# A change to a kernel

A Trainium2 kernel in raw Bass. Each change is traced through the code before it is run; then its result is given, and at the end why.

## The inputs

From the reference program:

~~~python
D_MODEL = 1024
BATCH = 1
SEQ = 256
DEPTH = 1
DEC_BATCH = 8
DEC_SEQ = 1
PAST_LEN = 2048
PAGE_SIZE = 128
BRANCH_W = D_MODEL // 2
SWA_HEAD_DIM = 64
SWA_HEADS = BRANCH_W // SWA_HEAD_DIM
SWA_KV_HEADS = 2
WINDOW = 128
SWA_BLOCK = 128
GDN_HEAD_DIM = 128
GDN_HEADS = BRANCH_W // GDN_HEAD_DIM
CONV_WIDTH = 4
GDN_CHUNK = 64
MEM_LEN = 256
MEM_HEADS = 4
MEM_HEAD_DIM = BRANCH_W // MEM_HEADS
N_BRANCH = 3
N_EXPERTS = 32
TOP_K = 4
D_FF = D_MODEL
SWIGLU_LIMIT = 7.0
SWIGLU_ALPHA = 1.702
MOE_BLOCK = 128
EPS = 1e-6
SWA_Q_W = SWA_HEADS * SWA_HEAD_DIM
SWA_KV_W = SWA_KV_HEADS * SWA_HEAD_DIM
GDN_W = GDN_HEADS * GDN_HEAD_DIM
GDN_CONV_W = 3 * GDN_W
MEM_W = MEM_HEADS * MEM_HEAD_DIM
GATE_W = N_BRANCH * D_MODEL
IN_SPLITS = (SWA_Q_W, SWA_KV_W, SWA_KV_W, GDN_W, GDN_W, GDN_W, GDN_W, GDN_HEADS, GDN_HEADS, MEM_W, GATE_W)
IN_WIDTH = sum(IN_SPLITS)
IN_OFFSETS = tuple(int(o) for o in np.cumsum(IN_SPLITS)[:-1])
kernel_name = 'hybrid_swa_gdn_mem_moe_step'
~~~

The reference program's inputs, by name, type and shape:

~~~text
x_prompt: float32 [1, 256, 1024]
x_sample: float32 [8, 1, 1024]
cache_swa_k: float32 [1, 8, 128, 2, 64]
cache_swa_v: float32 [1, 8, 128, 2, 64]
state_gdn: float32 [1, 8, 4, 128, 128]
state_conv: float32 [1, 8, 3, 1536]
cache_mem_k: float32 [1, 8, 256, 4, 128]
cache_mem_v: float32 [1, 8, 256, 4, 128]
mem_prompt: float32 [1, 256, 1024]
ln1_gain: float32 [1, 1024]
w_in: float32 [1, 1024, 6408]
q_norm_swa: float32 [1, 64]
k_norm_swa: float32 [1, 64]
swa_sinks: float32 [1, 8]
conv_w: float32 [1, 4, 1536]
a_log: float32 [1, 4]
dt_bias: float32 [1, 4]
gdn_norm: float32 [1, 128]
q_norm_mem: float32 [1, 128]
k_norm_mem: float32 [1, 128]
mem_norm: float32 [1, 1024]
w_mem_kv: float32 [1, 1024, 1024]
w_branch: float32 [1, 3, 512, 1024]
w_out: float32 [1, 1024, 1024]
ln2_gain: float32 [1, 1024]
w_router: float32 [1, 1024, 32]
b_router: float32 [1, 32]
w_mlp1: float32 [1, 32, 1024, 2048]
b_mlp1: float32 [1, 32, 2048]
w_mlp2: float32 [1, 32, 1024, 1024]
b_mlp2: float32 [1, 32, 1024]
~~~

## The kernel

This version passes the check below. Parts that the changes do not touch are left out, as marked.

~~~python
from contextlib import ExitStack
import concourse.bass as bass
from concourse import mybir
F32 = mybir.dt.float32
BF16 = mybir.dt.bfloat16
I32 = mybir.dt.int32
U32 = mybir.dt.uint32
ALU = mybir.AluOpType
ACT = mybir.ActivationFunctionType
AX = mybir.AxisListType.X
P = 128
D = 1024
KD = D // P
NP_TOK = 256
NB = 8
T = NP_TOK + NB
EPS = 1e-6
NEG = -1e30
HD_S, H_S, KV_S, WIN = 64, 8, 2, 128
HD_G, H_G = 128, 4
HD_M, H_M, MEM = 128, 4, 256
N_EXP, TOP_K = 32, 4
LIMIT, ALPHA = 7.0, 1.702
SLOTS, SLOT = 12, 2048
PRE_SLOTS = 8
BLK = 64
EXTRA = 16
N_ITEM = N_EXP + EXTRA + 2
N_BLK = -(-T // BLK)
CONV_FLAT = 3 + NP_TOK + 4 * NB
OFF_Z, OFF_AB, OFF_QM, OFF_GATE = 2304, 2816, 2824, 3336
BRANCHES = (0, 1, 2)
TOK = [(0, P), (P, P), (2 * P, NB)]
INVERSE = [
# ... lines 35 to 56 left out
INV_COPIES = sum(step[3][0] == "copy" for step in INVERSE)
def inverse_out(s, c):
    copies = sum(step[3][0] == "copy" for step in INVERSE[:s])
    if INVERSE[s][3][0] == "copy":
        return ("inv_act", copies + 1) if c else ("inv", 2 * s - copies + 1)
    return "inv", 2 * s - copies + 1 + c
CHAINS = {
# ... lines 64 to 93 left out
PRIMED = ("put", "y_evac")
def build_layer(nc, A, O):
    with ExitStack() as ctx:
        build_program(nc, ctx, A, O)
def build_program(nc, ctx, A, O):
    sems, signalled = {}, {}
    where = {name: (chain, i) for chain, steps in CHAINS.items() for i, (name, _) in enumerate(steps)}
    def handle(name):
        if name not in sems:
            sems[name] = ctx.enter_context(nc.semaphore(name))
        return sems[name]
    def sem(name):
        if name not in where:
            return handle(name)
        chain, i = where[name]
        signalled[name] = signalled.get(name, 0) + 1
        for before_it, count in CHAINS[chain][:i]:
            assert signalled.get(before_it, 0) == count, (name, before_it)
        assert signalled[name] <= CHAINS[chain][i][1], name
        return handle(chain)
    def at(name, n):
        if name not in where:
            return handle(name), n + (name in PRIMED)
        chain, i = where[name]
        return handle(chain), sum(count for _, count in CHAINS[chain][:i]) + n
    made = {}
    def link(eng, name, ins):
        made[name] = made.get(name, 0) + 1
        ins.then_inc(sem(name), 1)
        eng.wait_ge(*at(name, made[name]))
    ring = ctx.enter_context(nc.sbuf_tensor("ring", [P, SLOTS, SLOT], F32))
    ARENA = 28632
    arena = ctx.enter_context(nc.sbuf_tensor("arena", [P, ARENA], F32))
    top = [0]
    def take(n):
        top[0] += n
        assert top[0] <= ARENA, top[0]
        return arena[:, top[0] - n:top[0]]
    def cols(region, a, n):
        return region[:, a:a + n]
    def grid(v, n):
        return v.rearrange("p (k n) -> p k n", n=n)
    ident, ones, tri_strict = take(P), take(P), take(P)
# ... lines 137 to 154 left out
    xT, hT = grid(xT_flat, T), grid(hT_flat, T)
# ... lines 156 to 170 left out
    G = grid(G_flat, T)
# ... lines 172 to 195 left out
    B = [ctx.enter_context(nc.psum_tensor(f"bank{i}", [P, 512], F32)) for i in range(8)]
    LN1, LN2, LNM, C_GDN, C_QM, C_QS, C_KS, C_CONV = 0, 8, 16, 24, 25, 26, 27, 28
    w_in, w_mkv, w_br, w_out = A["w_in"][0], A["w_mem_kv"][0], A["w_branch"][0], A["w_out"][0]
    def columns(w, a):
        return [(0, SLOT, 256, w[:, a:a + 256].rearrange("(k p) n -> p k n", p=P))]
    pieces = [columns(w_in, OFF_QM + 256 * i) for i in range(2)]
    PC_MKV = len(pieces)
    pieces += [columns(w_mkv, 256 * i) for i in range(4)]
    PC_IN = len(pieces)
    pieces += [columns(w_in, 256 * i) for i in range(OFF_Z // 256)]
    N_PROJ = len(pieces)
    PC_LATE = {}
    def late_pieces(first, end):
        for i in range(first, end):
            PC_LATE[i] = len(pieces)
            pieces.append(columns(w_in, OFF_Z + 256 * i if i < 2 else OFF_GATE + 256 * (i - 2)))
    late_pieces(0, 8)
    PC_SWA = len(pieces)
# ... lines 214 to 216 left out
    PC_STATE = len(pieces)
# ... lines 218 to 220 left out
    PC_BR = {}
    def branch_pieces(n):
        PC_BR[n] = len(pieces)
        v = w_br[n].rearrange("(c p) d -> p c d", p=P)
        return [[(0, SLOT, 512, v[:, :, 512 * i:512 * i + 512])] for i in range(2)]
    pieces += branch_pieces(BRANCHES[0])
    mk, mv = (A[name][0].rearrange("b (c m) h d -> m (b c) (h d)", m=P) for name in ("cache_mem_k", "cache_mem_v"))
    PC_MK = len(pieces)
    pieces += [[(0, SLOT, 512, mk[:, 4 * i:4 * i + 4, :])] for i in range(4)]
    pieces += branch_pieces(BRANCHES[1])
    PC_MV = len(pieces)
    pieces += [[(0, SLOT, 512, mv[:, 4 * i:4 * i + 4, :])] for i in range(4)]
    pieces += branch_pieces(BRANCHES[2])
    PC_OUT = len(pieces)
    pieces += [columns(w_out, 256 * i) for i in range(4)]
    N_PRE = len(pieces)
    ODD_FREE = [("o_ready", 1), ("ms_q", 1), ("o_ready", 1), ("ms_o_ps", 8)]
# ... lines 238 to 251 left out
    def slot(i):
        return ring[:, i % PRE_SLOTS, :]
    def has_landed(eng, i):
        eng.wait_ge(landed[i % PRE_SLOTS], landed_at[i])
    odd_landed = [sem(f"odd_landed{q}") for q in range(4)]
    odd_first_landed = sem("odd_first_landed")
    def first_slot(p):
        return (N_PRE + p) % PRE_SLOTS
    def first_landed(eng, pair, u, p):
        s = first_slot(p)
        if p == 0:
            if u:
                eng.wait_ge(odd_first_landed, (pair + 1) * 16)
            else:
                eng.wait_ge(landed[s], (pair + 1) * 16 + landed_pre[s])
        elif p % 2 == 0:
            eng.wait_ge(landed[s], (pair * 2 + (u + 1)) * 16 + landed_pre[s])
    def first_piece(u, p):
        if u and p < 2:
            return odd_first_home[:, SLOT * p:SLOT * p + SLOT]
        return ring[:, first_slot(p), :]
    def second_landed(eng, pair, u, q):
        eng.wait_ge(odd_landed[q] if u else landed[PRE_SLOTS + q], (pair + 1) * 16)
    def second_piece(u, q):
        return odd_home[q] if u else ring[:, PRE_SLOTS + q, :]
    OB = [(B[5], B[6], B[7]), (B[0], B[1], B[2])]
    LATE_BANKS = [2, 3, 0, 1, 3, 4, 5, 7, 6, 7, 6, 7, 0, 1, 6, 7, 6] + [1 + (n + 1) % 2 for n in range(17, 23)] + [7, 3, 3, 3, 3]
    n_store = [0]
    MEM_BANKS = (5, 7, 2, 3)
    HN = [4, 5, 8, 4]
    HN_BASE = [0, 4, 9, 17]
# ... lines 283 to 317 left out
    OUTER_BANKS = [4, 5, 6, 7, 0, 1, 2, 4]
# ... lines 319 to 354 left out
    def tmp(place, n):
        used_tmp[place] += n
        return arena[:, used_tmp[place] - n:used_tmp[place]]
# ... lines 358 to 364 left out
    put = tmp(1, T)
    assert used_tmp[0] <= at_cv + 3072 and used_tmp[1] <= at_cv
    used_cols = [0]
    def moe(n):
        used_cols[0] += n
        assert used_cols[0] <= at_homes - at_mem
        return cols(region_mem, used_cols[0] - n, n)
# ... lines 372 to 379 left out
    def bc(v, n):
        return v.unsqueeze(len(v.shape)).broadcast_to([*v.shape, n])
    def mid(v, n):
        return v.unsqueeze(1).broadcast_to([v.shape[0], n, v.shape[1]])
    @block.sync
    def _(sp):
# ... lines 386 to 395 left out
        def load_first(e, u, p):
            s = first_slot(p)
            home = odd_first_home if u and p == 0 else ring[:, s:s + 2, :].rearrange("p s n -> p (s n)")
            sp.dma_start(home, w1[bass.ds(e, 1), p // 2, :, :].rearrange("e p n -> p (e n)")).then_inc(
                odd_first_landed if u and p == 0 else landed[s], 16)
        def load_second(e, u, q):
            sp.dma_start(second_piece(u, q), w2[bass.ds(e, 1), 2 * (q % 2) + q // 2, :, :].rearrange("e p n -> p (e n)")).then_inc(
                odd_landed[q] if u else landed[PRE_SLOTS + q], 16)
        def first_start(e, item, u):
            sp.wait_ge(*at("mm1", item * 8 - 16 + 2))
            load_first(e, u, 0)
        def first_rest(e, item, u):
            for p in range(2, 8, 2):
                sp.wait_ge(*at("mm1", item * 8 - 8 + (p + 2)))
                load_first(e, u, p)
        def second_matrix(e, item, u):
            for q in range(4):
                sp.wait_ge(*at("mm2", item * 4 - 8 + (q + 1)))
                load_second(e, u, q)
# ... lines 415 to 432 left out
        AHEAD = 4
# ... lines 434 to 467 left out
    def _(pool):
        def step(ins):
            link(pool, "pool_step", ins)
        step(pool.memset(arena[:, 0:3 * P], 1.0))
        step(pool.affine_select(out=ident, in_=ident, compare_op=ALU.is_equal, fill=0.0, base=0,
                                pattern=[[-1, P]], channel_multiplier=1))
        pool.nop().then_inc(sem("const_ready"), 1)
# ... lines 475 to 506 left out
        def spread(v, n):
            return v.broadcast_to([P, n])
# ... lines 509 to 515 left out
        def store(dst, src):
            pool.dma_start(dst, src).then_inc(sem("stored"), 16)
            n_store[0] += 1
# ... lines 519 to 553 left out
        pool.dma_start(b2_rows[0:N_EXP, :], A["b_mlp2"][0]).then_inc(sem("b2_landed"), 16)
    @block.tensor
    def _(pe):
        def mm(out, lhsT, rhs, start=True, stop=True):
            return nc.tensor.matmul(out, lhsT, rhs, start=start, stop=stop, skip_group_check=True)
        def tr(out, in_):
            n = in_.shape[0]
            return nc.tensor.transpose(out, in_, ident[0:n, 0:n])
        def stay_awake(bank, n, width=512):
            for _ in range(n):
                mm(bank[:, 0:width], ones, xT_flat[:, 0:width])
# ... lines 565 to 567 left out
        def evacuated(k):
            return at("x_evac", k) if k <= 5 else at("x_late", k - 5)
# ... lines 570 to 580 left out
        for c, (a, n) in enumerate(TOK):
            ins = mm(B[4][:, a:a + n], rs_col[0:n, c:c + 1].broadcast_to([n, P]), ident[0:n, 0:n])
        ins.then_inc(sem("rs_b"), 1)
        def turn_mem():
            pe.wait_ge(*at("mem_landed", 16))
            pe.wait_ge(*at("rsm_inv", 1))
            for c in range(2):
                ins = mm(B[4][:, P * c:P * c + P], rs_col[:, 3 + c:4 + c].broadcast_to([P, P]), ident)
            ins.then_inc(sem("mem_b"), 1)
            pe.wait_ge(*at("colp_ready", 1))
# ... lines 591 to 596 left out
        def project(i, half, n, rhs):
            if half == 0:
                has_landed(pe, i)
            if n >= 4:
                pe.wait_ge(*at("proj_evac", n - 3))
            w = grid(slot(i), 256)
            for k in range(KD):
                if n == 0:
                    pe.wait_ge(*at("hT_ready", k + 1))
                ins = mm(B[n % 4][:, 0:T], w[:, k, P * half:P * half + P], rhs[:, k, :], start=(k == 0), stop=(k == KD - 1))
            ins.then_inc(sem("proj"), 1)
        def late(n, after=None, blocks=range(KD), scores=None):
            if blocks[0] == 0:
                has_landed(pe, PC_LATE[n // 2])
                if after is not None:
                    pe.wait_ge(*at("late_out", after + 1))
                if scores is not None:
                    pe.wait_ge(*at("sw_s_evac", scores))
            w = grid(slot(PC_LATE[n // 2]), 256)
# ... lines 616 to 620 left out
        def branch(j, chunks=range(8)):
            for d in chunks:
                i = PC_BR[BRANCHES[j]] + d // 4
                has_landed(pe, i)
                w = grid(slot(i), 512)
                m = 8 * j + d
                if m >= 4:
                    pe.wait_ge(*at("merged", m - 3))
                for c in range(4):
                    ins = mm(B[4 + m % 4][:, 0:T], w[:, c, P * (d % 4):P * (d % 4) + P], oT[:, 4 * BRANCHES[j] + c, :],
                             start=(c == 0), stop=(c == 3))
                ins.then_inc(sem("branch"), 1)
        def norm_sums(s, lhsT, squares=G_flat):
            pe.wait_ge(*at("hn_sq", s + 1))
            for i in range(HN[s]):
                if i >= 4 or s:
                    pe.wait_ge(*at("hn_rt", max(HN_BASE[s], HN_BASE[s] + i - 3) if i >= 4 else HN_BASE[s]))
                mm(B[4 + i % 4][:, 0:T], lhsT, squares[:, T * i:T * i + T]).then_inc(sem("hn_ss"), 1)
# ... lines 639 to 717 left out
        def mm_scores(i, bank):
            h, q = i // 2, i % 2
            return mm(bank[:, 0:256], qm[:, h, P * q:P * q + P], KmT[:, h, :])
        def mm_turn(i, bank):
            tr(bank[:, 0:P], mm_s[:, i, 0:P])
            return tr(bank[:, P:2 * P], mm_s[:, i, P:2 * P])
        def mm_values(i):
            h, q = i // 2, i % 2
            pe.wait_ge(*at("mm_pT", i + 1))
            if q == 0 and h >= 2:
                pe.wait_ge(*at("mm_o", h - 1))
            for c in range(2):
                ins = mm(B[4 + h % 2][:, P * q:P * q + P], Vm[:, c, P * h:P * h + P], mm_pT[:, i % 2, P * c:P * c + P],
                         start=(c == 0), stop=(c == 1))
            ins.then_inc(sem("mm_o_ps"), 1)
# ... lines 733 to 744 left out
        def sw_scores(i, bank):
            r = HD_S * (i % 2)
            q, k = qsk[r:r + HD_S, i // 2, :], k_dup[r:r + HD_S, i // 4, :]
            mm(bank[:, 0:P], q[:, 0:P], k[:, 0:P])
            return mm(bank[:, P:3 * P], q[:, P:2 * P], k[:, 0:2 * P])
        def sw_turn(i, bank):
            for c in range(3):
                ins = tr(bank[:, P * c:P * c + P], sw_s3[:, i, P * c:P * c + P])
            return ins
        def sw_values(i):
            r, v = HD_S * (i % 2), HD_S * (i // 4)
            pe.wait_ge(*at("sw_pT", i + 1))
            if i % 2 == 0 and i >= 4:
                pe.wait_ge(*at("sw_o", i // 2 - 1))
            out = B[4 + (i // 2) % 2][r:r + HD_S, :]
            mm(out[:, 0:P], kv_nat[:, v:v + HD_S], sw_pT[:, i % 2, 0:P])
            mm(out[:, P:2 * P], kv_nat[:, v:v + HD_S], sw_pT[:, i % 2, P:2 * P], stop=False)
            mm(out[:, P:2 * P], kv_nat[:, P + v:P + v + HD_S], sw_pT[:, i % 2, 2 * P:3 * P],
               start=False).then_inc(sem("sw_o_ps"), 1)
        attend("sw", 8, ((10, None, None), (11, None, None), (12, None, 7), (13, None, 8)), sw_scores, sw_values, sw_turn)
        late(14, after=10, blocks=range(0, 2))
# ... lines 766 to 787 left out
        late(16, after=14)
        pe.wait_ge(*at("ss_p", 1))
        mm(B[3][:, 0:64], ss_pb[0:64, :], ident[0:64, 0:64])
        tr(B[5][:, 0:64], ss[0:64, 0:P]).then_inc(sem("ss_pT_ps"), 1)
        pe.wait_ge(*at("ss_pT", 1))
# ... lines 793 to 806 left out
        for c in range(2):
            for h in range(H_G):
                ins = mm(B[3 + c][:, P * h:P * h + P], beta_n[:, c, h:h + 1].broadcast_to([P, P]), ident)
            ins.then_inc(sem("gd_brow"), 1)
        pe.wait_ge(*at("late_out", 17))
# ... lines 812 to 855 left out
        def per_head(bank, left, right, name, **kw):
            for h in range(H_G):
                ins = mm(bank[:, P * h:P * h + P], left(h), right(h), **kw)
            if name:
                ins.then_inc(sem(name), 1)
# ... lines 861 to 875 left out
        for h in range(H_G):
            mm(B[5][:, P * h:P * h + P], s_one[:, h, :], q_dec[:, h, :], stop=False)
            ins = mm(B[5][:, P * h:P * h + P], v_new[:, h, :], intra[:, 4 + h, :], start=False)
        ins.then_inc(sem("gd_o1"), 1)
        per_head(B[2], lambda h: k_dec[:, 4 + h, :], lambda h: v_new[:, h, :], "gd_s2")
# ... lines 881 to 898 left out
        late(25, after=24)
# ... lines 900 to 902 left out
        late(26, after=25)
# ... lines 904 to 913 left out
        late(27, after=26, blocks=range(4, 8))
# ... lines 915 to 957 left out
        def router_round(i):
            pe.wait_ge(*at("x1", 4 * i + 4))
            for k in range(4 * i, 4 * i + 4):
                g = 32 * (k % 4)
                ins = mm(B[5][g:g + 32, 0:T], w_rt[:, k, :], xT[:, k, :], start=(i == 0), stop=(i == 1))
            ins.then_inc(sem("lg_ps"), 1)
        def square_round(i):
            pe.wait_ge(*at("ln_sq", 4 * i + 6))
            for k in range(4 * i, 4 * i + 4):
                g = 32 * (k % 4)
                ins = mm(B[6][g:g + 32, 0:T], ones[:, 0:32], G[:, k, :], start=(i == 0), stop=(i == 1))
            ins.then_inc(sem("sq_ps"), 1)
        def rows_of_h2(c, j):
            a, n = TOK[c]
            pe.wait_ge(*at("gain_x", 4 * j + 4))
            for k in range(4):
                ins = tr(B[H2_BANKS[c][j]][0:n, P * k:P * k + P], hT[:, 4 * j + k, a:a + n])
            ins.then_inc(sem("h2_nat_ps"), 1)
# ... lines 976 to 1005 left out
        for c, (a, n) in enumerate(TOK):
            for i in range(c):
                mm(B[5][0:n, 32 * c:32 * c + 32], ones[:, 0:n], sel_n[:, i, :], start=(i == 0), stop=False)
            ins = mm(B[5][0:n, 32 * c:32 * c + 32], tri_strict[0:n, 0:n], sel_n[0:n, c, :], start=(c == 0), stop=True)
        ins.then_inc(sem("rank"), 1)
        stay_awake(B[4], 2)
# ... lines 1012 to 1018 left out
        def gather_rows(u):
            pe.wait_ge(*at("pick_0", u + 1))
            for c, (a, n) in enumerate(TOK):
                for r in range(2):
                    ins = mm(B[6][64 * r:64 * r + 64, :], pick[0:n, c, BLK * u:BLK * u + BLK],
                             h2_nat[0:n, c, 512 * r:512 * r + 512], start=(c == 0), stop=(c == 2))
            ins.then_inc(sem("xn_ps"), 1)
        def turn_rows(u, bank):
            pe.wait_ge(*at("xn", u + 1))
            for k in range(4):
                ins = tr(bank[:, P * k:P * k + P], xn[:, P * k:P * k + P])
            ins.then_inc(sem("xg_ps"), 1)
# ... lines 1031 to 1041 left out
        H, TB, YB, SB = B[0:2], B[2:4], B[4], B[5:8]
        def first_layer(pair, u, between=None):
            for k in range(KD):
                first_landed(pe, pair, u, k)
                w = first_piece(u, k)
                for g in range(2):
                    for r in range(2):
                        a = D * g + 512 * r
                        ins = mm(H[g][64 * r:64 * r + 64, :], xg[:, k, BLK * u:BLK * u + BLK], w[:, a:a + 512],
                                 start=(k == 0), stop=(k == KD - 1))
                    if k == KD - 1 and g == 0:
                        ins.then_inc(sem("h_ps"), 1)
                ins.then_inc(sem("mm1"), 1)
                if between is not None:
                    between(k)
        def turn_hidden(pair, u):
            for half in range(2):
                for g in range(2):
                    if half == 0:
                        pe.wait_ge(*at(("h_act", "h_dve")[g], pair * 2 + (u + 1)))
                    for s in range(2):
                        a = 512 * g + 256 * half + s
                        ins = tr(TB[half][:, 256 * g + P * s:256 * g + P * s + P], h_sb[:, a:a + 255:2])
                ins.then_inc(sem("hT_ps"), 1)
        def second_layer(pair, u, js):
            for j in js:
                if j % 2 == 0:
                    pe.wait_ge(*at("act", pair * 4 + (2 * u + j // 2 + 1)))
                second_landed(pe, pair, u, j)
                w = second_piece(u, j)
                for k in range(2):
                    for r in range(2):
                        a = 256 * (j // 2) + P * k + BLK * (j % 2)
                        ins = mm(YB[64 * r:64 * r + 64, :], act_e[:, a:a + BLK],
                                 w[:, D * k + 512 * r:D * k + 512 * r + 512], start=(j == 0 and k == 0),
                                 stop=(j == 3 and k == 1))
                ins.then_inc(sem("mm2"), 1)
        def scatter(pair, ds, bias=False):
            for d in ds:
                if d >= 3:
                    pe.wait_ge(*at("acc_done", pair * 8 + (d - 2)))
                ins = mm(SB[d % 3][:, 0:T], y_e[:, P * d:P * d + P], put, stop=not bias)
                if bias:
                    ins = mm(SB[d % 3][:, 0:T], b2_rows[0:N_EXP, P * d:P * d + P], gate_T[0:N_EXP, :], start=False)
                ins.then_inc(sem("scat_ps"), 1)
        def gather_pair(half):
            for c, (a, n) in enumerate(TOK):
                ins = mm(SB[1 - half][:, :], pick[0:n, c, :], h2_nat[0:n, c, 512 * half:512 * half + 512],
                         start=(c == 0), stop=(c == 2))
            ins.then_inc(sem("xn_ps"), 1)
        def turn_pair(pair, half):
            pe.wait_ge(*at("xn", pair * 2 + (half + 3)))
            for k in range(4):
                ins = tr(SB[1 - half][:, P * k:P * k + P], xn_pair[:, 512 * half + P * k:512 * half + P * k + P])
            ins.then_inc(sem("xg_ps"), 1)
        def item_counts(k):
            if k == 1:
                pe.wait_ge(*at("more", 1))
                mm(B[7][:, 8:9], tri_strict, more_f)
                mm(B[7][0:1, 12:13], more_f, ones[:, 0:1]).then_inc(sem("more_ps"), 1)
            if k == 4:
                pe.wait_ge(*at("hot", 1))
                mm(B[7][0:1, 16:32], e_col, item_hot)
                mm(B[7][0:1, 32:48], thr_off, item_hot).then_inc(sem("hot_ps"), 1)
        def first_of_pair(pair, bias=False):
            first_layer(pair, 0)
            pe.wait_ge(*at("put", pair))
            pe.wait_ge(*at("y_evac", pair * 4))
            scatter(pair, range(0, 4), bias)
            turn_hidden(pair, 0)
            scatter(pair, range(4, 7), bias)
            second_layer(pair, 0, range(0, 2))
            scatter(pair, [7], bias)
            second_layer(pair, 0, range(2, 4))
        def second_of_pair(pair):
            first_layer(pair, 1)
            pe.wait_ge(*at("picks", pair + 1))
            pe.wait_ge(*at("acc_done", pair * 8 + 8))
            gather_pair(0)
            turn_hidden(pair, 1)
            gather_pair(1)
            pe.wait_ge(*at("gpicks", pair + 1))
            for c, (a, n) in enumerate(TOK):
                ins = tr(SB[2][:, a:a + n], gpick[0:n, c, :])
            ins.then_inc(sem("put_ps"), 1)
            pe.wait_ge(*at("y_evac", pair * 4 + 2))
            second_layer(pair, 1, range(0, 2))
            turn_pair(pair, 0)
            turn_pair(pair, 1)
            second_layer(pair, 1, range(2, 4))
        pe.nop().then_inc(sem("scat_ps"), 8)
        pe.wait_ge(*at("xg", 1))
        first_layer(0, 0, item_counts)
        gather_rows(1)
        turn_hidden(0, 0)
        pe.wait_ge(*at("items_ready", 1))
        turn_rows(1, B[7])
        second_layer(0, 0, range(0, 4))
        pe.wait_ge(*at("xg", 2))
        second_of_pair(0)
        n_loop = pe.value_load(item_count[0:1, 0:1], min_val=N_EXP // 2 - 1, max_val=(N_EXP + EXTRA) // 2 - 1)
        BIAS_PAIR = 8
        with pe.Fori(1, BIAS_PAIR) as pair:
            pe.wait_ge(*at("xg", pair * 2 + 2))
            first_of_pair(pair)
            second_of_pair(pair)
        pe.wait_ge(*at("xg", BIAS_PAIR * 2 + 2))
        pe.wait_ge(*at("gateT", 1))
        pe.wait_ge(*at("b2_landed", 16))
        first_of_pair(BIAS_PAIR, bias=True)
        second_of_pair(BIAS_PAIR)
        with pe.Fori(BIAS_PAIR + 1, n_loop) as pair:
            pe.wait_ge(*at("xg", pair * 2 + 2))
            first_of_pair(pair)
            second_of_pair(pair)
        pair = n_loop
        pe.wait_ge(*at("xg", pair * 2 + 2))
        first_of_pair(pair)
        def turn_x(c, half):
            a, n = TOK[c]
            for i in range(4):
                mm(OB[half][c][0:n, P * i:P * i + P], xT[:, 4 * half + i, a:a + n], ident, start=(i == 0), stop=False)
        def beside_first(k):
            if k == 0:
                pe.wait_ge(*at("acc_done", pair * 8 + 8))
            if k < 3:
                turn_x(k, 0)
            if k == 4:
                pe.wait_ge(*at("gpicks", pair + 1))
                for c, (a, n) in enumerate(TOK):
                    ins = tr(TB[1][:, a:a + n], gpick[0:n, c, :])
                ins.then_inc(sem("put_ps"), 1)
        first_layer(pair, 1, beside_first)
        pe.wait_ge(*at("put", pair + 1))
        turn_hidden(pair, 1)
        turn_x(0, 1)
        turn_x(1, 1)
        pe.wait_ge(*at("y_evac", pair * 4 + 2))
        second_layer(pair, 1, range(0, 2))
        turn_x(2, 1)
        second_layer(pair, 1, range(2, 4))
        for half in range(2):
            pe.wait_ge(*at("y_evac" if half == 0 else "y_last", pair * 4 + 3 if half == 0 else 1))
            for c, (a, n) in enumerate(TOK):
                mm(OB[half][c][0:n, :], put[:, a:a + n], y_e[:, 512 * half:512 * half + 512], start=False).then_inc(sem("y_ps"), 1)
    @block.scalar
    def _(act):
        fn = nc.scalar.activation
        def step(ins):
            link(act, "act_step", ins)
        def norm_root(s, scale):
            for i in range(HN[s]):
                act.wait_ge(*at("hn_ss", HN_BASE[s] + i + 1))
                if i == 0 and s:
                    act.wait_ge(*at("hn_done", HN_BASE[s]))
                fn(rt[:, i, :], B[4 + i % 4][:, 0:T], ACT.Ln, bias=eps_col, scale=scale).then_inc(sem("hn_rt"), 1)
            act.wait_ge(*at("hn_rt", HN_BASE[s] + HN[s]))
            fn(rt[:, 0:HN[s], :], rt[:, 0:HN[s], :], ACT.Exp, scale=-0.5).then_inc(sem("hn_inv"), 1)
        act.dma_start(xs_nat[0:NB, :], A["x_sample"].rearrange("b l d -> (b l) d")).then_inc(sem("xs_landed"), 16)
        rows = [(LN1, 8, A["ln1_gain"][0].rearrange("(k p) -> k p", p=P)),
                (LN2, 8, A["ln2_gain"][0].rearrange("(k p) -> k p", p=P)),
                (LNM, 8, A["mem_norm"][0].rearrange("(k p) -> k p", p=P)),
                (C_GDN, 1, A["gdn_norm"]), (C_QM, 1, A["q_norm_mem"]),
                (C_CONV, 48, A["conv_w"][0].rearrange("j (c p) -> (j c) p", p=P))]
        for r, n, src in rows:
            act.dma_start(prm[r:r + n, :], src).then_inc(sem("prm_landed"), 16)
        for half in range(2):
            act.dma_start(prm[C_QS:C_QS + 1, 64 * half:64 * half + 64], A["q_norm_swa"]).then_inc(sem("prm_landed"), 16)
            act.dma_start(prm[C_KS:C_KS + 1, 64 * half:64 * half + 64], A["k_norm_swa"]).then_inc(sem("prm_landed"), 16)
        act.dma_start(cst_nat[0:24, :], A["state_conv"][0].rearrange("b j n -> (b j) n")).then_inc(sem("cst_landed"), 16)
        def late_to_sbuf(*chunks):
            for n in chunks:
                act.wait_ge(*at("late_ps", n + 1))
                dst = zT[:, n, :] if n < 4 else gates[:, n - 4, :]
                fn(dst, B[LATE_BANKS[n]][:, 0:T], ACT.Copy).then_inc(sem("late_out"), 1)
# ... lines 1217 to 1224 left out
        act.wait_ge(*at("ln_sq", 1))
        fn(rs_col[0:NB, 2:3], rs_col[0:NB, 2:3], ACT.Sqrt, bias=eps_col[0:NB, :], scale=1.0 / D)
        fn(rs_col[:, 0:2], rs_col[:, 0:2], ACT.Sqrt, bias=eps_col, scale=1.0 / D).then_inc(sem("ln_rt"), 1)
        act.wait_ge(*at("mem_landed", 16))
        for c in range(2):
            ins = fn(squares[3 + c], mem_nat[:, c, :], ACT.Square, accum_out=rs_col[:, 3 + c:4 + c])
        ins.then_inc(sem("ln_sq"), 1)
        act.wait_ge(*at("ln_sq", 2))
        fn(rs_col[:, 3:5], rs_col[:, 3:5], ACT.Sqrt, bias=eps_col, scale=1.0 / D).then_inc(sem("ln_rt"), 1)
        act.wait_ge(*at("mem_b", 1))
        fn(rsm, B[4][:, 0:NP_TOK], ACT.Copy).then_inc(sem("rsm_ready"), 1)
# ... lines 1236 to 1248 left out
        act.wait_ge(*at("kn_ss", 1))
        fn(stat[:, 8:16], stat[:, 0:8], ACT.Sqrt, bias=eps_col, scale=1.0 / HD_M).then_inc(sem("kn_rt"), 1)
        def conv_sigmoid(c):
            act.wait_ge(*at("conv_y", c + 1))
            if c >= 2:
                act.wait_ge(*at("conv_done", c - 1))
            fn(conv_sg[:, c % 2, :], conv_y[:, c % 2, :], ACT.Sigmoid).then_inc(sem("conv_sg"), 1)
# ... lines 1256 to 1290 left out
        step(fn(gt1, gt1, ACT.Exp))
        step(fn(gt1, gt1, ACT.Ln, bias=1.0))
        step(fn(beta_n, ab_n[:, :, 4:8], ACT.Exp, scale=-1.0))
        fn(alog_b, alog_b, ACT.Exp).then_inc(sem("dc_act"), 1)
# ... lines 1295 to 1304 left out
        for i in range(8):
            ins = fn(mm_s[:, i, :], mm_s[:, i, :], ACT.Exp, bias=stat[:, 8 + i:9 + i], scale=HD_M ** -0.5,
                     accum_out=stat[:, 16 + i:17 + i])
        ins.then_inc(sem("mm_e"), 1)
# ... lines 1309 to 1315 left out
        for i in range(8):
            fn(sw_s3[:, i, 0:P], sw_s3[:, i, 0:P], ACT.Exp, bias=stat[:, 16 + i:17 + i], accum_out=stat[:, 32 + i:33 + i])
            fn(sw_s3[:, i, P:3 * P], sw_s3[:, i, P:3 * P], ACT.Exp, bias=stat[:, 24 + i:25 + i],
               accum_out=stat[:, 40 + i:41 + i])
        fn(stat[:, 48:64], stat[:, 48:64], ACT.Exp).then_inc(sem("sw_e"), 1)
# ... lines 1321 to 1331 left out
        act.wait_ge(*at("ss_m", 1))
        fn(ss[0:64, :], ss[0:64, :], ACT.Exp, bias=stat[0:64, 1:2], accum_out=stat[0:64, 2:3])
        fn(stat[0:64, 3:4], stat[0:64, 5:6], ACT.Exp, bias=stat[0:64, 1:2]).then_inc(sem("ss_e"), 1)
        late_to_sbuf(15, 16)
        act.wait_ge(*at("gd_small", 1))
# ... lines 1337 to 1372 left out
        def gate_sigmoids(i):
            act.wait_ge(*at("late_out", 8 * i + 12))
            own = gates_flat[:, 8 * i * T:8 * (i + 1) * T]
            fn(own, own, ACT.Sigmoid).then_inc(sem("gates"), 1)
# ... lines 1377 to 1384 left out
        act.wait_ge(*at("ms_m", 1))
        fn(ms[0:32, :], ms[0:32, :], ACT.Exp, bias=stat[0:32, 1:2], scale=HD_M ** -0.5,
           accum_out=stat[0:32, 2:3]).then_inc(sem("ms_e"), 1)
        for j in range(2):
# ... lines 1389 to 1391 left out
        for k in range(KD):
            act.wait_ge(*at("x1", k + 1))
            fn(G[:, k, :], xT[:, k, :], ACT.Square).then_inc(sem("ln_sq"), 1)
            fn(hT[:, k, :], xT[:, k, :], ACT.Copy, scale=colp[:, LN2 + k:LN2 + k + 1]).then_inc(sem("gain_x"), 1)
        act.wait_ge(*at("gdn_stored", 1))
        act.wait_ge(*at("lg_ps", 2))
        fn(lgT, B[5][:, 0:T], ACT.Copy).then_inc(sem("lgT"), 1)
        act.wait_ge(*at("lg_nat", 1))
        fn(rs_n[:, 0:2], grid(B[4][:, 0:P], 64)[:, :, 32], ACT.Sqrt, bias=eps_col, scale=1.0 / D)
        fn(rs_n[0:NB, 2:3], B[4][0:NB, P + 32:P + 33], ACT.Sqrt, bias=eps_col[0:NB, :], scale=1.0 / D).then_inc(sem("rs_root"), 1)
        fn(stat[:, 101:102], eps_col, ACT.Exp)
        act.wait_ge(*at("rs_ready", 1))
# ... lines 1404 to 1412 left out
        def xg_half(i):
            return xg[:, 4 * i:4 * i + 4, :].rearrange("p k n -> p (k n)")
        def rows_evac(u):
            act.wait_ge(*at("xn_ps", u + 1))
            fn(xn, B[6][:, :], ACT.Copy).then_inc(sem("xn"), 1)
        def turned_evac(u, bank):
            act.wait_ge(*at("xg_ps", u + 1))
            fn(xg[:, :, BLK * u:BLK * u + BLK].rearrange("p (r k) n -> p r k n", r=2),
               bank[:, :].rearrange("p (k r n) -> p r k n", k=4, r=2), ACT.Copy).then_inc(sem("xg"), 1)
# ... lines 1422 to 1431 left out
        ins.then_inc(sem("b1_done"), 1)
        for name in ("put", "y_evac"):
            act.nop().then_inc(sem(name), 1)
        def gate_half(pair, u, half):
            act.wait_ge(*at("glu", pair * 4 + (2 * u + half + 1)))
            fn(sg[half], hid[half][:, 0:256], ACT.Sigmoid, scale=ALPHA).then_inc(sem("sg"), 1)
        def out_rows(pair, u, parts=range(2)):
            act.wait_ge(*at("mm2", pair * 8 + (4 * u + 4)))
            for r in parts:
                fn(y_e[64 * u:64 * u + 64, 512 * r:512 * r + 512], B[4][64 * r:64 * r + 64, :], ACT.Copy).then_inc(sem("y_evac"), 1)
        def glu_evac(pair, u):
            act.wait_ge(*at("h_ps", pair * 2 + (u + 1)))
            fn(h_sb[:, 0:512], B[0][:, :], ACT.Copy).then_inc(sem("h_act"), 1)
        def put_evac(pair, bank):
            act.wait_ge(*at("put_ps", pair + 1))
            fn(put, bank[:, 0:T], ACT.Copy).then_inc(sem("put"), 1)
        def first_of_pair(pair):
            fn(stat[:, 101:102], eps_col, ACT.Sigmoid)
            glu_evac(pair, 0)
            gate_half(pair, 0, 0)
            gate_half(pair, 0, 1)
            out_rows(pair, 0)
        def pair_rows_evac(pair, half):
            act.wait_ge(*at("xn_ps", pair * 2 + (half + 3)))
            fn(xn_pair[:, 512 * half:512 * half + 512], B[6 - half][:, :], ACT.Copy).then_inc(sem("xn"), 1)
        def second_of_pair(pair):
            glu_evac(pair, 1)
            pair_rows_evac(pair, 0)
            gate_half(pair, 1, 0)
            pair_rows_evac(pair, 1)
            gate_half(pair, 1, 1)
            put_evac(pair, B[7])
            for half in range(2):
                act.wait_ge(*at("xg_ps", pair * 2 + (half + 3)))
                fn(xg_half(half), B[6 - half][:, :], ACT.Copy).then_inc(sem("xg"), 1)
            out_rows(pair, 1)
# ... lines 1468 to 1477 left out
        with act.Fori(1, n_loop) as pair:
            first_of_pair(pair)
            second_of_pair(pair)
        pair = n_loop
        first_of_pair(pair)
        put_evac(pair, B[3])
        glu_evac(pair, 1)
# ... lines 1485 to 1487 left out
        for half in range(2):
            act.wait_ge(*at("y_ps", 3 * half + 1))
            fn(y_out[:, 0, 512 * half:512 * half + 512], OB[half][0][:, :], ACT.Copy).then_inc(sem("y_act"), 1)
            if half == 1:
                act.wait_ge(*at("y_ps", 6))
                fn(y_out[0:NB, 2, 512:1024], OB[1][2][0:NB, :], ACT.Copy).then_inc(sem("y_act"), 1)
    @block.vector
    def _(dve):
        v = nc.vector
        def step(ins):
            link(dve, "dve_step", ins)
        def norm_scale(s, dst, gains):
            dve.wait_ge(*at("hn_inv", s + 1))
            for i in range(HN[s]):
                v.scalar_tensor_tensor(dst(i), dst(i), gains(i), rt[:, i, :], ALU.mult, ALU.mult).then_inc(sem("hn_done"), 1)
        def column(i):
            return colp[:, i:i + 1]
# ... lines 1505 to 1509 left out
        for k in range(KD):
            dve.wait_ge(*at("x_T", k + 1))
            v.tensor_copy(xT[:, k, :], B[k % 4][:, 0:T]).then_inc(sem("x_evac" if k < 5 else "x_late"), 1)
            if k == 4:
                dve.wait_ge(*at("ln_rt", 1))
# ... lines 1515 to 1520 left out
        for k in range(KD):
            v.scalar_tensor_tensor(hT[:, k, :], xT[:, k, :], column(LN1 + k), B[4][:, 0:T], ALU.mult,
                                   ALU.mult).then_inc(sem("hT_ready"), 1)
        dve.wait_ge(*at("ln_rt", 2))
# ... lines 1525 to 1536 left out
        for g in range(4):
            for t in range(2):
                a = 36 * g + 16 * t
                v.tensor_copy(own_item[32 * g:32 * g + 32, 4 * t:4 * t + 4], ident[32 * g:32 * g + 32, a:a + 4])
            v.tensor_copy(fold[32 * g:32 * g + 32, :], ident[32 * g:32 * g + 32, 32 * g:32 * g + 32])
        dve.wait_ge(*at("ln_sq", 2))
        v.memset(cin[:, :, 0:3], 0.0)
# ... lines 1544 to 1715 left out
        for s, (kind, a, b, what) in enumerate(INVERSE):
            for c in range(1 if what[0] == "copy" else 2):
# ... lines 1718 to 1721 left out
                if what[0] == "parts":
                    g4 = slice(4 * c, 4 * c + 4)
                    step(v.tensor_tensor(inv[1][:, g4, :], grid(ps, P), mid(diag16, 4), ALU.mult))
                    step(v.tensor_tensor(inv_flat[2][:, own], ps, inv_flat[1][:, own], ALU.subtract))
                    step(v.tensor_tensor(inv[3][:, g4, :], mid(ident, 4), inv[1][:, g4, :], ALU.subtract))
                    ins = v.tensor_tensor(inv[0][:, g4, :], inv[0][:, g4, :], mid(diag16, 4), ALU.mult)
                elif what[0] == "copy":
# ... lines 1729 to 1751 left out
        def by_bh(u):
            return u.rearrange("p h b -> p b h")
# ... lines 1754 to 1761 left out
        dg = gs_dg[0:8, :].rearrange("p (s b h) -> p s b h", s=2, h=4)
        v.tensor_tensor(dg[:, 0], bc(ident[0:8, 0:8], 4), mid(beta_n[0:8, 2, :], 8), ALU.mult)
        dve.wait_ge(*at("gs_eg", 1))
        v.tensor_tensor(dg[:, 1], bc(ident[0:8, 0:8], 4), mid(gt1[0:8, 2, :], 8), ALU.mult).then_inc(sem("gs_kq"), 1)
        dve.wait_ge(*at("gs_ps", 1))
        v.tensor_copy(gs_by_row[:, 0:512], B[0][:, :]).then_inc(sem("gs_half_dve"), 1)
# ... lines 1768 to 1797 left out
        def merge(j, chunks=range(8)):
            n = BRANCHES[j]
            for d in chunks:
                dve.wait_ge(*at("branch", 8 * j + d + 1))
                ps = B[4 + d % 4][:, 0:T]
                if j == 0:
                    v.tensor_tensor(mT[:, d, :], ps, gates[:, 8 * n + d, :], ALU.mult).then_inc(sem("merged"), 1)
                else:
                    step(v.tensor_tensor(mtmp[:, d % 2, :], ps, gates[:, 8 * n + d, :], ALU.mult))
                    v.tensor_tensor(mT[:, d, :], mT[:, d, :], mtmp[:, d % 2, :], ALU.add).then_inc(sem("merged"), 1)
        dve.wait_ge(*at("gd_s2", 1))
        v.tensor_copy(pick8[0:8, :, :], bc(ident[0:8, 0:8], P))
        dve.wait_ge(*at("ms_q_ps", 1))
        v.tensor_copy(q_nat8[0:8, :], B[0][0:8, :]).then_inc(sem("ms_q"), 1)
# ... lines 1812 to 1851 left out
        for d in range(8):
            dve.wait_ge(*at("out_ps", d + 1))
            v.tensor_tensor(xT[:, d, :], xT[:, d, :], B[d % 4][:, 0:T], ALU.add).then_inc(sem("x1"), 1)
        step(v.memset(lg_n, 0.0))
        v.memset(top_flat, 0.0)
# ... lines 1857 to 1911 left out
        E_STEPS = 12
        def expert_of(i):
            return dve.value_load(item_expert[0:1, bass.ds(i, 1)], min_val=0, max_val=N_EXP - 1)
        def first_of(i):
            return dve.value_load(item_first[0:1, bass.ds(i, 1)], min_val=0, max_val=BLK * N_BLK)
        def lin_evac(pair, u):
            dve.wait_ge(*at("mm1", pair * 16 + (8 * u + 8)))
            v.tensor_copy(h_sb[:, 512:1024], B[1][:, :]).then_inc(sem("h_dve"), 1)
        def accumulate(pair, ds):
            for d in ds:
                dve.wait_ge(*at("scat_ps", pair * 8 + (d + 1)))
                v.tensor_tensor(xT[:, d, :], xT[:, d, :], B[5 + d % 3][:, 0:T], ALU.add).then_inc(sem("acc_done"), 1)
        def activate(pair, u, half, b1):
            n = 2 * u + half
            t = hid[half]
            own = b1[:, 8 * half:8 * half + 8]
            dve.wait_ge(*at("hT_ps", pair * 4 + (n + 1)))
            v.tensor_tensor(grid(t, BLK), grid(B[2 + half][:, :], BLK), bc(own, BLK), ALU.add).then_inc(sem("e_step"), 1)
            dve.wait_ge(*at("e_step", pair * E_STEPS + (3 * n + 1)))
            v.tensor_scalar(t[:, 0:256], t[:, 0:256], LIMIT, None, ALU.min).then_inc(sem("glu"), 1)
            v.tensor_scalar(t[:, 256:512], t[:, 256:512], LIMIT, -LIMIT, ALU.min, ALU.max).then_inc(sem("e_step"), 1)
            dve.wait_ge(*at("glu", pair * 4 + (n + 1)))
            dve.wait_ge(*at("e_step", pair * E_STEPS + (3 * n + 2)))
            v.scalar_tensor_tensor(t[:, 256:512], t[:, 256:512], 1.0, t[:, 0:256], ALU.add, ALU.mult).then_inc(sem("e_step"), 1)
            dve.wait_ge(*at("e_step", pair * E_STEPS + (3 * n + 3)))
            dve.wait_ge(*at("sg", pair * 4 + (n + 1)))
            v.tensor_tensor(act_e[:, 256 * half:256 * half + 256], t[:, 256:512], sg[half], ALU.mult).then_inc(sem("act"), 1)
        def b1_of(e):
            if isinstance(e, int):
                return b1_e[:, e, :]
            return b1_e[:, bass.ds(e, 1), :].rearrange("p i f -> p (i f)")
        def block_of(first):
            return places[:, 0:BLK] if first is None else places[:, bass.ds(first, BLK)]
        def expert_col(t, n, c, e):
            return t[0:n, c, e:e + 1] if isinstance(e, int) else t[0:n, c, bass.ds(e, 1)]
        def first_expert(pair, e):
            lin_evac(pair, 0)
            accumulate(pair, range(0, 4))
            activate(pair, 0, 0, b1_of(e))
            accumulate(pair, range(4, 6))
            activate(pair, 0, 1, b1_of(e))
            accumulate(pair, range(6, 8))
        def gated_picks(own):
            for u, (e, first) in enumerate(own):
                for c, (a, n) in enumerate(TOK):
                    ins = v.tensor_scalar(gpick[0:n, c, BLK * u:BLK * u + BLK], block_of(first)[0:n, :],
                                          expert_col(pos_n, n, c, e), expert_col(gate_n, n, c, e), ALU.is_equal, ALU.mult)
            ins.then_inc(sem("gpicks"), 1)
        def next_picks(u, e, first):
            for c, (a, n) in enumerate(TOK):
                ins = v.tensor_scalar(pick[0:n, c, BLK * u:BLK * u + BLK], block_of(first)[0:n, :],
                                      expert_col(pos_n, n, c, e), None, ALU.is_equal)
            return ins
        dve.nop().then_inc(sem("acc_done"), 8)
        lin_evac(0, 0)
        activate(0, 0, 0, b1_of(0))
        activate(0, 0, 1, b1_of(0))
        dve.wait_ge(*at("xn_ps", 2))
        next_picks(0, 2, None)
        next_picks(1, 3, None).then_inc(sem("picks"), 1)
        gated_picks([(0, None), (1, None)])
        lin_evac(0, 1)
        activate(0, 1, 0, b1_of(1))
        activate(0, 1, 1, b1_of(1))
        dve.wait_ge(*at("items_ready", 1))
        n_loop = dve.value_load(item_count[0:1, 0:1], min_val=N_EXP // 2 - 1, max_val=(N_EXP + EXTRA) // 2 - 1)
        with dve.Fori(1, n_loop) as pair:
            own_e = [expert_of(pair * 2 + u) for u in range(2)]
            first_expert(pair, own_e[0])
            next_picks(0, expert_of(pair * 2 + 2), first_of(pair * 2 + 2))
            next_picks(1, expert_of(pair * 2 + 3), first_of(pair * 2 + 3)).then_inc(sem("picks"), 1)
            gated_picks([(own_e[u], first_of(pair * 2 + u)) for u in range(2)])
            lin_evac(pair, 1)
            activate(pair, 1, 0, b1_of(own_e[1]))
            activate(pair, 1, 1, b1_of(own_e[1]))
        pair = n_loop
        own_e = [expert_of(pair * 2 + u) for u in range(2)]
        first_expert(pair, own_e[0])
        gated_picks([(own_e[u], first_of(pair * 2 + u)) for u in range(2)])
        lin_evac(pair, 1)
        activate(pair, 1, 0, b1_of(own_e[1]))
        activate(pair, 1, 1, b1_of(own_e[1]))
        dve.wait_ge(*at("mm2", pair * 8 + 8))
        v.tensor_copy(y_e[64:128, 512:1024], B[4][64:128, :]).then_inc(sem("y_last"), 1)
        for half in range(2):
            dve.wait_ge(*at("y_ps", 3 * half + 2))
            v.tensor_copy(y_out[:, 1, 512 * half:512 * half + 512], OB[half][1][:, :]).then_inc(sem("y_dve"), 1)
            if half == 0:
                dve.wait_ge(*at("y_ps", 3))
                v.tensor_copy(y_out[0:NB, 2, 0:512], OB[0][2][0:NB, :]).then_inc(sem("y_dve"), 1)
_INS = ['x_prompt', 'x_sample', 'cache_swa_k', 'cache_swa_v', 'state_gdn', 'state_conv', 'cache_mem_k', 'cache_mem_v',
        'mem_prompt', 'ln1_gain', 'w_in', 'q_norm_swa', 'k_norm_swa', 'swa_sinks', 'conv_w', 'a_log', 'dt_bias',
        'gdn_norm', 'q_norm_mem', 'k_norm_mem', 'mem_norm', 'w_mem_kv', 'w_branch', 'w_out', 'ln2_gain', 'w_router',
        'b_router', 'w_mlp1', 'b_mlp1', 'w_mlp2', 'b_mlp2']
_OUTS = [('y_p', (1, 256, 1024)), ('y_s', (8, 1, 1024)), ('swa_kp', (1, 1, 128, 2, 64)), ('swa_vp', (1, 1, 128, 2, 64)),
         ('swa_ks', (1, 8, 128, 2, 64)), ('swa_vs', (1, 8, 128, 2, 64)), ('gdn_p', (1, 1, 4, 128, 128)),
         ('gdn_s', (1, 8, 4, 128, 128)), ('conv_p', (1, 1, 3, 1536)), ('conv_s', (1, 8, 3, 1536)),
         ('mem_k', (1, 1, 256, 4, 128)), ('mem_v', (1, 1, 256, 4, 128))]
def kernel(**inputs):
    import numpy as _np
    import concourse.bacc as _bacc
    from concourse import mybir as _mybir
    from concourse.bass_utils import run_bass_kernel_spmd as _run
    nc = _bacc.Bacc("TRN2", target_bir_lowering=False, num_devices=1)
    arrays, A, O = {}, {}, {}
    for name in _INS:
        a = _np.ascontiguousarray(inputs[name])
        arrays[f"in_{name}"] = a
        A[name] = nc.dram_tensor(f"in_{name}", a.shape, _mybir.dt.from_np(a.dtype), kind="ExternalInput").ap()
    for name, shape in _OUTS:
        O[name] = nc.dram_tensor(f"out_{name}", shape, _mybir.dt.float32, kind="ExternalOutput").ap()
# ... lines 2023 to 2026 left out
~~~

## The check

Each version is built for the chip and then run in the instruction-level simulator with its race detector on. The run must end, and the outputs must be finite and agree with the reference within bounds. A version can fail by a data race, a semaphore race, a deadlock, NaN or inf, wrong values, a read of memory that it has not written, or a refusal by the build. The simulator fills memory that was never written with NaN and refuses most reads of bytes that still belong to an earlier tile.

## Change 1, to the kernel above

~~~diff
--- before.py
+++ after.py
@@ -1103,11 +1103,16 @@
                 pe.wait_ge(*at("hot", 1))
                 mm(B[7][0:1, 16:32], e_col, item_hot)
                 mm(B[7][0:1, 32:48], thr_off, item_hot).then_inc(sem("hot_ps"), 1)
-        def first_of_pair(pair, bias=False):
-            first_layer(pair, 0)
+        def first_of_pair(pair, bias=False, early=0):
+            def beside(k):
+                if k == 1 and early:
+                    pe.wait_ge(*at("put", pair))
+                    pe.wait_ge(*at("y_evac", pair * 4))
+                    scatter(pair, range(0, early), bias)
+            first_layer(pair, 0, beside)
             pe.wait_ge(*at("put", pair))
             pe.wait_ge(*at("y_evac", pair * 4))
-            scatter(pair, range(0, 4), bias)
+            scatter(pair, range(early, 4), bias)
             turn_hidden(pair, 0)
             scatter(pair, range(4, 7), bias)
             second_layer(pair, 0, range(0, 2))
@@ -1156,17 +1161,17 @@
             second_of_pair(pair)
         pair = n_loop
         pe.wait_ge(*at("xg", pair * 2 + 2))
-        first_of_pair(pair)
+        first_of_pair(pair, early=4)
         def turn_x(c, half):
             a, n = TOK[c]
             for i in range(4):
-                mm(OB[half][c][0:n, P * i:P * i + P], xT[:, 4 * half + i, a:a + n], ident, start=(i == 0), stop=False)
+                nc.tensor.matmul(OB[half][c][0:n, P * i:P * i + P], xT[:, 4 * half + i, a:a + n], ident, start=(i == 0),
+                                 stop=False, is_transpose=True, skip_group_check=True)
         def beside_first(k):
-            if k == 0:
+            if k == 1:
                 pe.wait_ge(*at("acc_done", pair * 8 + 8))
-            if k < 3:
-                turn_x(k, 0)
-            if k == 4:
+                for c in range(3):
+                    turn_x(c, 0)
                 pe.wait_ge(*at("gpicks", pair + 1))
                 for c, (a, n) in enumerate(TOK):
                     ins = tr(TB[1][:, a:a + n], gpick[0:n, c, :])
@@ -1174,12 +1179,10 @@
         first_layer(pair, 1, beside_first)
         pe.wait_ge(*at("put", pair + 1))
         turn_hidden(pair, 1)
-        turn_x(0, 1)
-        turn_x(1, 1)
+        for c in range(3):
+            turn_x(c, 1)
         pe.wait_ge(*at("y_evac", pair * 4 + 2))
-        second_layer(pair, 1, range(0, 2))
-        turn_x(2, 1)
-        second_layer(pair, 1, range(2, 4))
+        second_layer(pair, 1, range(0, 4))
         for half in range(2):
             pe.wait_ge(*at("y_evac" if half == 0 else "y_last", pair * 4 + 3 if half == 0 else 1))
             for c, (a, n) in enumerate(TOK):
@@ -1944,9 +1947,12 @@
             return places[:, 0:BLK] if first is None else places[:, bass.ds(first, BLK)]
         def expert_col(t, n, c, e):
             return t[0:n, c, e:e + 1] if isinstance(e, int) else t[0:n, c, bass.ds(e, 1)]
-        def first_expert(pair, e):
+        def first_expert(pair, e, early=False):
+            if early:
+                accumulate(pair, range(0, 4))
             lin_evac(pair, 0)
-            accumulate(pair, range(0, 4))
+            if not early:
+                accumulate(pair, range(0, 4))
             activate(pair, 0, 0, b1_of(e))
             accumulate(pair, range(4, 6))
             activate(pair, 0, 1, b1_of(e))
@@ -1986,7 +1992,7 @@
             activate(pair, 1, 1, b1_of(own_e[1]))
         pair = n_loop
         own_e = [expert_of(pair * 2 + u) for u in range(2)]
-        first_expert(pair, own_e[0])
+        first_expert(pair, own_e[0], early=True)
         gated_picks([(own_e[u], first_of(pair * 2 + u)) for u in range(2)])
         lin_evac(pair, 1)
         activate(pair, 1, 0, b1_of(own_e[1]))
~~~

### Trace

1. The diff, in order.
 - PE `first_of_pair`: gains `early` and a `beside(k)` hook that scatters d 0..early-1 at k == 1. Touches SB = B5..B7, `put`, `y_e`, and semaphores `put`, `y_evac`, `acc_done`, `scat_ps`.
 - PE last pair: calls it with `early=4`.
 - `turn_x`: becomes a matmul with `is_transpose=True` into OB banks, reading xT.
 - `beside_first`: all three half-0 turns and the gpick transposes (B3) move to k == 1.
 - After `turn_hidden(pair, 1)`: all three half-1 turns (B0, B1, B2) come before `second_layer(pair, 1, ...)`, which becomes one call over j 0..3.
 - DVE `first_expert`: with `early`, `accumulate` of d 0..3 precedes `lin_evac`, for the last pair only.

2. Hook, loop trips. For pair 1, a middle pair such as 5, and BIAS_PAIR 8, `early` is 0, so `if k == 1 and early` does nothing and `range(early, 4)` is 0..3. Issue order is as before. DVE in the loop keeps `early=False`, so it runs `lin_evac` and then `accumulate`. Both sides are unchanged there.

3. Hook, last pair n. After k = 1, PE waits on `at("put", pair)`, which is n+1 with the priming; ACT's nop gives 1 and `put_evac` of pairs 0..n-1 gives n. It then waits on `y_evac` 4n+1: the nop plus four per earlier pair. ACT's last contribution is `out_rows(n-1, 1)`, whose mm2 increments PE issued before. Both waits are met without any later PE work.

4. Can the hook deadlock at d = 3? `scatter` waits there on `acc_done` 8n+1. The DVE nop gives 8 and pairs 1..n-1 give 8 each, totalling 8n, so one accumulate of this pair is needed. DVE now starts with `accumulate(pair, range(0, 4))`, whose d = 0 needs `scat_ps` 8n+1, signalled by PE's first early scatter. `lin_evac`, which needs all eight mm1 steps, comes afterwards. The cycle that an unmoved DVE order would give is absent.

5. Are B5..B7 free at k = 1? B6 and B5 were last written by `turn_pair`, and ACT's reads signal `xg`; PE waits `at("xg", pair * 2 + 2)` before the layer. B7 held the gpick transposes, read by `put_evac`, which `put` covers. The layer's own groups sit in B0 and B1, so a `start` in B5..B7 does not clear their bits: the Trainium skill confines the clear to one bank and the written quadrants. The later scatters d 4, 5, 6 wait 8n+2, +3, +4, all from the early accumulates. d = 7 waits 8n+5, from accumulate 4 after the first `activate`, which needs only the hidden turns already issued. This closes.

6. Does the transposing `turn_x` lose the later addition? Inputs are fp32 and the output is fp32; `in_` is [128, n], the identity [128, 128], the output [n, 128], the same arrangement as `tr`. For i = 0 `start` clears the bank's bits. For i = 1..3 the columns are disjoint with clear bits, so they overwrite. The final `mm(OB[half][c][0:n, :], put..., start=False)` must add, which needs bits set. The Trainium skill's PSUM page reports that an fp32 transpose does set them and limits the never-accumulating rule to 1- and 2-byte elements. The numbers should stand. How the builder checks such a call is not printed, and nothing rests on it.

7. `beside_first` at k == 1. PE waits `acc_done` 8n+8, meaning every accumulate is done, so xT is final and B5..B7 have been read. DVE reaches that point through both `activate` calls of u = 0, which depend on ACT's `gate_half(pair, 0, ...)` and on PE turns already issued. `gpicks` n+1 follows in DVE order and needs no newer PE result. B3, target of the gpick transposes, was last read by `activate(pair, 0, 1)`; DVE waits on that read's `e_step` before going on, so `gpicks` implies it finished. ACT's `put_evac(pair, B[3])` then signals `put` n+2 with the priming, awaited before `turn_hidden(pair, 1)` overwrites B3. This place closes.

8. The half-1 turns. `OB` is `[(B[5], B[6], B[7]), (B[0], B[1], B[2])]`, so c = 0 writes B0, c = 1 writes B1, c = 2 writes B2. B0 is read by `glu_evac` (`h_act`) and B1 by `lin_evac` (`h_dve`). `turn_hidden(pair, 1)` waits both at 2n+2 in its half 0, so c = 0 and c = 1 are ordered after those reads.

9. Is B2 free for c = 2? `TB = B[2:4]`, so `turn_hidden` half 0 writes the hidden transposes into B2 and signals `hT_ps` 4n+3. DVE consumes it in `activate(pair, 1, 0, ...)`: `dve.wait_ge(*at("hT_ps", pair * 4 + (n + 1)))` with local n = 2, then `v.tensor_tensor(grid(t, BLK), grid(B[2 + half][:, :], BLK), ...)` reading all of B2.
 PE goes on with half 1 into B3, then four transposes into B0, four into B1, then `turn_x(2, 1)` into `B[2][0:8, 0:512]`. No `wait_ge` lies between `turn_hidden`'s half-0 signal and this write that names anything DVE does after reading B2. Half 1 of `turn_hidden` has no wait either, since it is guarded by `if half == 0`.

10. Which wait used to order that pair? Before the change, `turn_x(2, 1)` followed `second_layer(pair, 1, range(0, 2))`. Its j = 0 does `pe.wait_ge(*at("act", pair * 4 + (2 * u + j // 2 + 1)))`, that is `act` 4n+3. That increment comes from the end of `activate(pair, 1, 0)`, after DVE waited on its own `e_step` for the B2 read. The new order puts the write ahead of this wait. The intervening `y_evac` 4n+2 wait also comes after the turns, and concerns `out_rows(pair, 0)` in any case.

11. Could another path order them? PE's last waits before the write are `put`, `h_act` and `h_dve`; all are met by work that precedes the B2 read. DVE cannot read until `hT_ps`, and PE does not pause after giving it. So the read by DVE and the write by PE share B2, partitions 0..7, quadrant 0, with nothing ordering them. The Trainium skill's PSUM page calls a TensorE write beside a VectorE read of one bank and quadrant a collision; if the write lands first, the hidden rows are also lost.

12. Remaining places. `second_layer(pair, 1, range(0, 4))` waits `act` 4n+3 and 4n+4 as before. The OB[0] additions wait `y_evac` 4n+3 plus priming, and OB[1] waits `y_last`; their order is unchanged. The lines of ACT's last pair after `glu_evac(pair, 1)` are left out, and they cannot protect B2 because PE performs no wait there.

13. Weighing. The early scatter and transpose flags hold on the printed lines. The missing order on B2 is present on every run, since no semaphore path exists between DVE's read and PE's `turn_x(2, 1)`. Wrong values could follow from it, but the race detector should meet the unordered accesses first. The forecast is a data race on B2 in the last pair.

Verdict before the run: it fails with a data race (chance of passing: 4 in 100).

### Result

The version failed with a data race.

~~~text
PsumBankConflict: PSUM bank conflict (core 0): DVE READ(bank2) and the earlier PE WRITE(bank2) both use PSUM bank 2, partitions 0-31, and nothing orders them: the earlier instruction is PE instruction #3516 and engine DVE is only synchronized with PE instructions through #3500.
Prior Instruction I-3534 :  PE Matmult out=[dt.float32@bank2_set+384:[[512, 8], [1, 128]]] in=[dt.float32@arena_set:[[28632, 128], [1, 128]], dt.float32@arena_set+3958:[[28632, 128], [1, 8]]] start_tensor_calc=False stop_tensor_calc=False is_transpose=True tile_size=(128, 32) tile_position=(0, 0) 
Current Instruction I-5873 : DVE TensorTensor out=[dt.float32@arena_set+10606:[[28632, 128], [1, 512]]] in=[dt.float32@bank2_set:[[512, 128], [1, 512]], dt.float32@arena_set:R[DVE_tmp_5880][[28632, 128], [1, 8], [0, 64]]] op=AluOpType.add  update:S[e_step]++1
~~~

## Trying a fix

Step 9 found it: PE #3516, writing bank 2 at +384, is the last matmul of `turn_x(2, 1)`; the DVE add is `activate(pair, 1, 0)`, synchronized only through #3500. PE needs `act` 4n+3 first, which `second_layer` already awaits, so the turn goes behind it.

~~~diff
--- before.py
+++ after.py
@@ -1180,8 +1180,9 @@
         pe.wait_ge(*at("put", pair + 1))
         turn_hidden(pair, 1)
-        for c in range(3):
+        for c in range(2):
             turn_x(c, 1)
         pe.wait_ge(*at("y_evac", pair * 4 + 2))
         second_layer(pair, 1, range(0, 4))
+        turn_x(2, 1)
         for half in range(2):
             pe.wait_ge(*at("y_evac" if half == 0 else "y_last", pair * 4 + 3 if half == 0 else 1))
~~~

`second_layer` waits for `act` 4n+3, which DVE signals after its `e_step` wait covers the B2 read, so the turn is ordered. DVE's work on B3 needs no later PE result, so no cycle arises. The `y_ps` additions still follow all turns. The remaining risk is the transposing `turn_x` under `start=False` additions, which this fault may have hidden; fp32 transposes set the written-bits, so passing is likely. Chance of passing: 88 in 100.

The patched version passed the check.

The run confirms that the race on B2 is gone and that no second failure lay behind it in the simulator; the patched version was not run on a chip. The patch cures the fault. "PE needs `act` 4n+3 first" is too strong: the bias add's own `e_step` increment already marks the read done. Given up is the early issue of `turn_x(2, 1)`, which now also follows the `act` 4n+4 wait. The `sg` increments behind `act` 4n+3 and 4n+4 come from ACT lines of the last pair that are left out, so "DVE's work on B3 needs no later PE result" rests partly on them. The move itself adds no cycle, since `turn_x` signals nothing and PE's waits keep their order.

## Why change 1 failed

Two engines that use one PSUM bank and quadrant need an order between them; the rule is in the message and on the page that step 11 cites. Before the change the order came from `second_layer(pair, 1, range(0, 2))`, issued ahead of the third turn: its wait at j = 0 is signalled after the read. By that page a chip raises `PSUM_COLLISION` if the two accesses meet in time.

The trace in hindsight. Steps 9 to 11 decided it: the message confirms the unordered pair, and the diff shows the lost wait.

Step 5 has one false phrase: the first `activate` "needs only the hidden turns already issued". It also waits for `sg`, which ACT's `gate_half` signals after `glu`, and accumulate 4 needs `scat_ps` 8n+5. PE issues that scatter without waiting for accumulate 4, and ACT needs no later PE work, so step 5 still closes.

The trace named no second fault. The patched version keeps the early scatter and the transposing `turn_x`, so in the simulator the doubts of steps 4 to 7 did not turn into a failure.

To carry over. When an access to a PSUM bank is moved ahead of other work on its engine, check whether that work contained the wait that ordered it against another engine's access to the same bank and quadrant.
